# A change to a kernel

A Trainium2 kernel in raw Bass. Each change is traced through the code before it is run; then its result is given, and at the end why.

## The inputs

From the reference program:

~~~python
D_MODEL = 1024
BATCH = 1
SEQ = 256
DEPTH = 2
CHUNK = 64
Q_BLOCK = 128
HEAD_DIM = 64
FOX_HEADS = 12
FOX_WIDTH = FOX_HEADS * HEAD_DIM
DIFF_HEADS = 6
DIFF_QK_WIDTH = DIFF_HEADS * 2 * HEAD_DIM
DIFF_V_DIM = 2 * HEAD_DIM
DIFF_V_WIDTH = DIFF_HEADS * DIFF_V_DIM
MEM_HEADS = 4
MEM_WIDTH = MEM_HEADS * HEAD_DIM
MEM_TOKENS = 256
MIX_WIDTH = FOX_WIDTH + MEM_WIDTH
ROPE_THETA = 500000.0
ROT_DIM = HEAD_DIM // 4
D_FF = 256 * ((8 * D_MODEL // 3 + 255) // 256)
N_EXPERTS = 8
TOP_K = 2
EXPERT_FF = 7 * D_MODEL // 2
N_A = DEPTH // 2
N_B = DEPTH - N_A
N_DENSE = (DEPTH + 1) // 2
N_MOE = DEPTH // 2
EPS = 1e-5
MAX_START = 4096
kernel_name = "yoco_fox_diffattn_mem_moe_trunk"
_drawn_inputs = setup_inputs
def setup_inputs(seed: int = 0) -> dict:
    key = jax.random.key(seed)
    ks = jax.random.split(key, 26)
    f32 = jnp.float32
    def w(k, shape, fan_in):
        return jax.random.normal(k, shape, f32) * (fan_in ** -0.5)
    def gain(k, shape):
        return 1.0 + 0.02 * jax.random.normal(k, shape, f32)
    start = jax.random.randint(ks[2], (BATCH, 1), 0, MAX_START, dtype=jnp.int32)
    positions = start + jnp.arange(SEQ, dtype=jnp.int32)[None, :]
    a_cols = 3 * FOX_WIDTH + FOX_HEADS + MEM_WIDTH
    return {
        "x": jax.random.normal(ks[0], (BATCH, SEQ, D_MODEL), f32),
        "mem": jax.random.normal(ks[1], (BATCH, MEM_TOKENS, D_MODEL), f32),
        "positions": positions,
        "mix_norm_g": gain(ks[3], (DEPTH, D_MODEL)),
        "ffn_norm_g": gain(ks[4], (DEPTH, D_MODEL)),
        "mem_norm_g": gain(ks[5], (DEPTH, D_MODEL)),
        "w_mem_kv": w(ks[6], (DEPTH, D_MODEL, 2 * MEM_WIDTH), D_MODEL),
        "w_out": w(ks[7], (DEPTH, MIX_WIDTH, D_MODEL), MIX_WIDTH),
        "w_in_a": w(ks[8], (N_A, D_MODEL, a_cols), D_MODEL),
        "b_forget": 0.1 * jax.random.normal(ks[9], (N_A, FOX_HEADS), f32),
        "w_q_b": w(ks[10], (N_B, D_MODEL, DIFF_QK_WIDTH + MEM_WIDTH), D_MODEL),
        "lambda_q1": 0.1 * jax.random.normal(ks[11], (N_B, HEAD_DIM), f32),
        "lambda_k1": 0.1 * jax.random.normal(ks[12], (N_B, HEAD_DIM), f32),
        "lambda_q2": 0.1 * jax.random.normal(ks[13], (N_B, HEAD_DIM), f32),
        "lambda_k2": 0.1 * jax.random.normal(ks[14], (N_B, HEAD_DIM), f32),
        "subln_g": gain(ks[15], (N_B, DIFF_V_DIM)),
        "kv_norm_g": gain(ks[16], (D_MODEL,)),
        "w_kv_shared": w(ks[17], (D_MODEL, DIFF_QK_WIDTH + DIFF_V_WIDTH), D_MODEL),
        "w_gate_up_dense": w(ks[18], (N_DENSE, D_MODEL, 2 * D_FF), D_MODEL),
        "w_down_dense": w(ks[19], (N_DENSE, D_FF, D_MODEL), D_FF),
        "w_router": w(ks[20], (N_MOE, D_MODEL, N_EXPERTS), D_MODEL),
        "w_gate_up_moe": w(ks[21], (N_MOE, N_EXPERTS, D_MODEL, 2 * EXPERT_FF), D_MODEL),
        "w_down_moe": w(ks[22], (N_MOE, N_EXPERTS, EXPERT_FF, D_MODEL), EXPERT_FF),
        "final_norm_g": gain(ks[23], (D_MODEL,)),
    }
def setup_inputs(seed=0):
    import zlib
    import numpy as np
    out = dict(_drawn_inputs(seed))
    spreads = {}
    factors = {'mem_norm_g': 5.764,
     'subln_g': 18.918,
     'kv_norm_g': 2.936,
     'final_norm_g': 8.448,
     'ffn_norm_g': 3.191}
    for name, (base, spread) in spreads.items():
        noise = np.random.default_rng([zlib.crc32(name.encode()), seed]).standard_normal(out[name].shape)
        drawn = base * np.exp(spread * noise) if base else spread * noise
        out[name] = __import__('jax').numpy.asarray(drawn.astype(out[name].dtype))
    for name, factor in factors.items():
        out[name] = (out[name] * factor).astype(out[name].dtype)
    return out
~~~

## The kernel

This version passes the check below. Parts that the changes do not touch are left out, as marked.

~~~python
import math
from contextlib import ExitStack
import concourse.bass as bass
from concourse import mybir
import numpy as np
P = 128
F32, F32R, BF16 = mybir.dt.float32, mybir.dt.float32r, mybir.dt.bfloat16
I32, U32 = mybir.dt.int32, mybir.dt.uint32
ALU, ACT, AX = mybir.AluOpType, mybir.ActivationFunctionType, mybir.AxisListType
D, SEQ, MEM = 1024, 256, 256
KC = D // P
NT = SEQ // P
HD = 64
FOX_H, DIFF_H, MEM_H = 12, 6, 4
FOX_W, MEM_W = FOX_H * HD, MEM_H * HD
DV = 2 * HD
# ... lines 17 to 20 left out
EPS = 1e-5
# ... lines 22 to 24 left out
UNIT = 2048
RAW, SPLIT = 6, 3
AHEAD = 4
WIDE = 256
PROJ = ([("mk", 0), ("mv", 0), ("qm", 0)]
# ... lines 30 to 34 left out
P_QM, P_A, P_OUT0, P_M1, P_KV, P_OUT1, P_END = 2, 3, 12, 16, 18, 28, 32
# ... lines 36 to 42 left out
EXTRAS = [U_MOE + MOE_UNITS * (N_EXP - 1) + pos for pos in (2, 8, 14, 20)]
TB_USES = (["T0", "oneT"] + [f"T{j}" for j in range(1, 6)] + ["gather0", "gather1", "T6"]
           + [f"back{i}" for i in range(4)])
TB = len(TB_USES)
# ... lines 47 to 53 stand in the diff
HEADS0 = [("mem", h) for h in range(MEM_H)] + [("fox", h) for h in range(FOX_H)]
N0 = len(HEADS0)
DENSE0 = [[(4, 0), (4, 1)], [(5, 0), (5, 1)], [(6, 0), (6, 1)], [(7, 0), (7, 1)], [(8, 0)], [(8, 1)], [(9, 0)], [(9, 1)],
# ... lines 57 to 75 left out
    return [p for p, c in DENSE0[s] if c == 1]
def takes(p):
    return sum(what != "rows" for what, _ in PROJ[:p + 1])
# ... lines 79 to 85 stand in the diff
    return c in EXTRAS
def ring(c):
    return c - sum(x < c for x in EXTRAS)
# ... lines 89 to 96 left out
def proj_bank(p):
    if p < P_OUT0:
        return 4 + p % 3
    return 4 + (p - P_M1 if p < P_KV else (p - P_KV) % 3)
# ... lines 101 to 130 left out
def build(nc, x, mem, positions, mix_norm_g, ffn_norm_g, mem_norm_g, w_mem_kv, w_out, w_in_a, b_forget, w_q_b,
          lambda_q1, lambda_k1, lambda_q2, lambda_k2, subln_g, kv_norm_g, w_kv_shared, w_gate_up_dense,
          w_down_dense, w_router, w_gate_up_moe, w_down_moe, final_norm_g, out):
    with ExitStack() as ctx:
        def sb(name, shape, dt=F32):
            return ctx.enter_context(nc.sbuf_tensor(name, shape, dt))
        def sem(name):
            return ctx.enter_context(nc.semaphore(name))
        raw = sb("raw", [P, RAW, UNIT])
        whi = sb("whi", [P, SPLIT, UNIT], F32R)
        wlo = sb("wlo", [P, SPLIT, UNIT], F32R)
        X = sb("X", [P, NT, D])
        hn = sb("hn", [P, NT, D])
        gain = sb("gain", [P, D])
        op_hi = [sb(f"op_hi{i}", [P, KC, SEQ], F32R) for i in range(2)]
        op_lo = [sb(f"op_lo{i}", [P, KC, SEQ], F32R) for i in range(2)]
        tok = sb("tok", [P, NT, D])
        attn = sb("attn", [P, len(EXTRAS) - 1, UNIT])
        def part(i, lo, hi, chunks):
            return attn[:, i, lo:hi].rearrange("p (c n) -> p c n", c=chunks)
        qT, kT, v = part(0, 0, 2 * FOX_W, 6), part(1, 0, 2 * FOX_W, 6), part(2, 0, 2 * FOX_W, NT)
        qmT = part(0, 2 * FOX_W, UNIT, 2)
# ... lines 153 to 159 stand in the diff
        h2T_hi = [sb(f"h2T_hi{i}", [P, 512], F32R) for i in range(2)]
        h2T_lo = [sb(f"h2T_lo{i}", [P, 512], F32R) for i in range(2)]
        gate_act, h2 = prob[0:2], probT[0:2]
        slot_oh = sb("slot_oh", [P, NT, P], F32R)
        slot_ohT = sb("slot_ohT", [P, SEQ], F32R)
        mix_gain = attn[:, 2, 0:D]
        small_T = prob[3][0:FOX_H, 0:SEQ]
        spare = [prob[0], prob[1], prob[2], probT[0]]
        xT = [prob[1], prob[2], prob[3], probT[1]]
        spare6 = [prob[0], probT[0], prob[0], probT[0]]
        xg_hi, xg_lo = op_hi[1][:, :, 0:P], op_lo[1][:, :, 0:P]
        ye_hi, ye_lo = op_hi[1][:, :, P:2 * P], op_lo[1][:, :, P:2 * P]
        ident = sb("ident", [P, P])
        ident_bf = sb("ident_bf", [P, P], BF16)
        upper = sb("upper", [P, SEQ])
# ... lines 175 to 191 left out
        ang = sb("ang", [P, 3, NT, HALF])
        cosv = sb("cosv", [P, NT, HALF])
# ... lines 194 to 199 stand in the diff
        fg = sb("fg", [P, 3, NT, FOX_H])
        ncum = sb("ncum", [P, SEQ + P], F32R)
# ... lines 202 to 230 left out
        bank = [ctx.enter_context(nc.psum_tensor(f"bank{i}", [P, 512], F32)) for i in range(8)]
        raw_in = [sem(f"raw_in{i}") for i in range(RAW)]
        extra_in = [sem(f"extra_in{i}") for i in range(len(EXTRAS))]
# ... lines 234 to 240 stand in the diff
        gain_out = sem("gain_out")
        mem_gain_in = sem("mem_gain_in")
# ... lines 243 to 252 left out
        norm_ss, norm_var, norm_std = sem("norm_ss"), sem("norm_var"), sem("norm_std")
# ... lines 254 to 257 left out
        hn_ready = sem("hn_ready")
        tr_ready = sem("tr_ready")
        fill_hi = sem("fill_hi")
        fill_lo = sem("fill_lo")
# ... lines 262 to 304 left out
        def proj_source(p):
            what, i = PROJ[p]
            c = WIDE * i
            if what in ("mk", "mv"):
                c = MEM_W * (what == "mv")
                return mem_kv_v[i][:, :, c:c + WIDE]
            if what in ("q", "k", "v"):
                c += FOX_W * "qkv".index(what)
                return in_a_v[:, :, c:c + WIDE]
            if what == "qm" and i == 0:
                return in_a_v[:, :, 3 * FOX_W + FOX_H:3 * FOX_W + FOX_H + MEM_W]
            if what == "qm":
                return q_b_v[:, :, FOX_W:FOX_W + MEM_W]
            if what == "rows":
                return out_v[p >= P_KV][:, 2 * i:2 * i + 2, :]
            if what == "kd":
                return kv_v[:, :, c:c + WIDE]
            if what == "vd":
                return kv_v[:, :, FOX_W + c:FOX_W + c + WIDE]
            return q_b_v[:, :, c:c + WIDE]
        def wide(t3, slot):
            return t3[:, slot, :].rearrange("p (k n) -> p k n", k=KC)
        def head_cols(p):
            what, i = PROJ[p]
# ... lines 329 to 340 left out
        def _(sp):
            def load(c, turns, src, shape):
                if is_extra(c):
                    i = EXTRAS.index(c)
                    sp.wait_ge(o_tr, 3)
                    dst, landed = extra_slot[i].rearrange("p (k n) -> p k n", k=shape), extra_in[i]
                else:
                    r = ring(c)
                    if not (isinstance(turns, int) and r + RAW * turns < RAW):
                        sp.wait_ge(lo_ready, unit_at(r - RAW) + RAW * turns + 1)
                    dst, landed = raw[:, r % RAW, :].rearrange("p (k n) -> p k n", k=shape), raw_in[r % RAW]
# ... lines 352 to 361 stand in the diff
                    src = down_v[:, bass.ds(2 * (j + moved), 2), :]
                    return load(c, turns, src, 2)
                col = (D_FF if kind == "U" else 0) + WIDE * (j + moved)
                load(c, turns, gu_v[:, :, bass.ds(col, WIDE)], KC)
# ... lines 366 to 375 left out
            def expert_loads(ps):
                def expert(e, extra=False):
# ... lines 378 to 381 left out
                    def go(kind, j):
                        for a in range(2):
                            c = base + moe_pos(kind, j, a)
                            if kind == "D":
                                src = dn_e[:, 4 * j + 2 * a:4 * j + 2 * a + 2, :]
                            else:
                                col = (E_FF if kind == "U" else 0) + 512 * j
                                src = gu_e[:, 4 * a:4 * a + 4, col:col + 512]
# ... lines 390 to 404 left out
            flag = load_flag(sp)
            with sp.If(flag == 1):
                sp.wait_ge(x_added, 4 + 2 * NT)
                sp.dma_start(hn[:], hn_rows.rearrange("(t p) d -> p t d", p=P)).then_inc(hn_again, 16)
# ... lines 409 to 415 stand in the diff
        def _(pool):
            gains = [mem_norm_g[0], mix_norm_g[0], mem_norm_g[1], ffn_norm_g[0], kv_norm_g, mix_norm_g[1],
                     ffn_norm_g[1], final_norm_g]
            def load_gain(n, applied):
                pool.wait_ge(hn_ready, applied)
                g = gains[n].rearrange("(a d) -> a d", a=1)
                pool.dma_start(gain[:], g.to_broadcast([P, D])).then_inc(gain_in, 16)
            g = nc.gpsimd
            g.memset(ones_row, 1.0).then_inc(ones_ready, 1)
            g.memset(ident[:], 0.0).then_inc(masks, 1)
# ... lines 426 to 434 left out
            g.affine_select(out=upper[:], in_=upper[:], compare_op=ALU.is_ge, fill=0.0, base=0,
                            pattern=[[1, SEQ]], channel_multiplier=-1).then_inc(masks, 1)
# ... lines 437 to 442 left out
            g.tensor_copy(ident_bf[:], ident[:]).then_inc(masks, 1)
# ... lines 444 to 453 left out
            smalls = [
                (small_w[:], in_a_v[:, :, 3 * FOX_W:3 * FOX_W + FOX_H]),
                (b_f[:], b_forget[0:1, :].to_broadcast([P, FOX_H])),
                (subln[:], subln_g[0:1, :].to_broadcast([P, DV])),
                (pos_i[:], positions[0].rearrange("(t p) -> p t", p=P)),
            ] + [(lam_v[:, i, :], l[0:1, :].to_broadcast([P, HD]))
# ... lines 460 to 472 stand in the diff
            pool.wait_ge(cum_ready, 1)
            g.iota(slot_no[:], pattern=[[1, SEQ]], base=1, channel_multiplier=0,
                   allow_small_or_imprecise_dtypes=True).then_inc(slots_ready, 1)
            g.iota(tok_f[:], pattern=[[P, NT], [0, 2]], base=0, channel_multiplier=1,
# ... lines 477 to 483 stand in the diff
                for h in range(2):
                    cols = slice(512 * h, 512 * (h + 1))
# ... lines 486 to 498 stand in the diff
            for e in range(1, N_EXP):
                pool.wait_ge(rows_out, e)
# ... lines 501 to 515 left out
        def _(act):
            a = nc.scalar
            own = [0]
            def step(ins):
                own[0] += 1
                ins.then_inc(act_step, 1)
                act.wait_ge(act_step, own[0])
            def split_hi(c, turns=0):
                if is_extra(c):
                    src = extra_slot[EXTRAS.index(c)]
                    act.wait_ge(extra_in[EXTRAS.index(c)], 16)
                else:
                    r = ring(c)
                    src = raw[:, r % RAW, :]
                    act.wait_ge(raw_in[r % RAW], (r // RAW + 1) * 16 + turns * 16)
                if not (isinstance(turns, int) and c + RAW * turns < SPLIT):
                    act.wait_ge(unit_used, c + RAW * turns - SPLIT + 1)
                a.copy(whi[:, c % SPLIT, :], src).then_inc(hi_ready, 1)
            def sqrt_table():
                a.activation(warm[:], warm[:], ACT.Sqrt)
            def square_piece(t, cols, i, dst=spare):
                return a.activation(dst[2 * t + i][:], X[:, t, cols], ACT.Square, accum_out=ss_part[:, t, i:i + 1])
# ... lines 538 to 551 stand in the diff
                if q % 2:
                    ins.then_inc(norm_ss, 1)
            def sum_norm(n, ready, base):
                for q in range(3):
                    sum_squares(q, ready, base)
                norm_sqrt(n, 0)
                sum_squares(3, ready, base)
                norm_sqrt(n, 1)
            def norm_fill_hi(n, parts=range(4)):
                buf = op_hi[FILL_BUF[NORM_FILL[n]]]
                for g in parts:
                    act.wait_ge(tr_ready, 4 * n + g + 1)
# ... lines 564 to 581 stand in the diff
            act.wait_ge(small_in, 16 * N_SMALL)
            a.copy(small_hi[:], small_w[:]).then_inc(small_hi_ready, 1)
            a.activation(warm[:], warm[:], ACT.Exp)
            split_until(5)
            def exp0(s):
# ... lines 587 to 590 left out
                for t, c0, c1 in spans_of(HEADS0[s][0]):
                    ins = a.activation(pr[:, c0:c1], b[:, c0:c1], ACT.Exp, bias=negm[:, s, t:t + 1],
                                       accum_out=rsum[:, s, t:t + 1])
                ins.then_inc(exp_done, 1)
            def copy0(s):
# ... lines 596 to 599 left out
                a.copy(probT[s % 2][:, 0:w], bank[2][:, 0:w]).then_inc(pT_out, 1)
            def pair_hi0(pr):
                act.wait_ge(pv_ready, 2 * pr + 2)
                a.copy(op_hi[FILL_BUF[2]][:, pair_chunk(pr), :],
                       bank[3][:, 0:SEQ]).then_inc(fill_hi, 1)
# ... lines 605 to 860 left out
        def _(dve):
            d = nc.vector
            own = [0]
            def step(ins):
                own[0] += 1
                ins.then_inc(dve_step, 1)
                dve.wait_ge(dve_step, own[0])
            def split_lo(c, turns=0):
                dve.wait_ge(hi_ready, c + RAW * turns + 1)
# ... lines 870 to 876 stand in the diff
            def norm_mean(n, t, parts=0):
                dve.wait_ge(norm_ss, norm_count(n, t))
                if parts:
                    step(d.tensor_reduce(stat[:, n, 0, t:t + 1], ss_part[:, t, 0:parts], AX.X, ALU.add))
                d.tensor_scalar(stat[:, n, 1, t:t + 1], stat[:, n, 0, t:t + 1], 1.0 / D, EPS, ALU.mult,
                                ALU.add).then_inc(norm_var, 1)
            def norm_scale(n, t):
# ... lines 884 to 891 stand in the diff
                    dve.wait_ge(mix_gain_in, 16)
                else:
# ... lines 894 to 900 stand in the diff
                norm_mean(n, 0)
                norm_scale(n, 0)
                apply_gain(n, src, n, 0, 0)
                norm_mean(n, 1)
                apply_gain(n, src, n, 0, 1)
                norm_scale(n, 1)
                for h in range(2):
                    apply_gain(n, src, n, 1, h)
            def sum_norm(n, banks, ready, counts, done):
                for q in range(4):
                    if q == 3:
                        norm_mean(n, 0, 2)
                    t, cols = q // 2, slice(512 * (q % 2), 512 * (q % 2 + 1))
                    dve.wait_ge(ready[q], counts[q])
                    d.tensor_tensor(X[:, t, cols], X[:, t, cols], bank[banks + q][:], ALU.add).then_inc(done, 1)
# ... lines 916 to 922 left out
            def norm_fill_lo(n, parts=range(4)):
                f = NORM_FILL[n]
                hi, lo = op_hi[FILL_BUF[f]], op_lo[FILL_BUF[f]]
                for g in parts:
                    t, h = g // 2, g % 2
                    dve.wait_ge(fill_hi, int(FILL[f]) - 3 + g)
                    d.tensor_tensor(lo[:, 4 * h:4 * h + 4, t * P:(t + 1) * P],
                                    bank[g][:].rearrange("p (c n) -> p c n", c=4),
                                    hi[:, 4 * h:4 * h + 4, t * P:(t + 1) * P].bitcast(F32),
                                    ALU.subtract).then_inc(fill_lo, 1)
            def take(p):
                what, i = PROJ[p]
# ... lines 935 to 941 stand in the diff
                elif what == "q":
                    ins = d.tensor_scalar(qT[:, 2 * i:2 * i + 2, :], b2, SCALE, None, ALU.mult)
                elif what == "k":
                    ins = d.tensor_copy(kT[:, 2 * i:2 * i + 2, :], b2)
                elif what in ("v", "vd"):
                    ins = d.tensor_copy(v[:, :, cols], b2)
                elif what == "qm":
                    ins = d.tensor_scalar(qmT[:], b2, SCALE, None, ALU.mult)
                elif what == "kd":
                    ins = d.tensor_copy(head_cols(p), b2)
# ... lines 952 to 962 stand in the diff
            split_until(4)
            dve.wait_ge(small_hi_ready, 1)
            d.tensor_tensor(small_lo[:], small_w[:], small_hi[:].bitcast(F32), ALU.subtract).then_inc(small_lo_ready, 1)
            split_until(5)
            def lambda_dots():
                dve.wait_ge(small_in, 16 * N_SMALL)
                lam4 = lam_v.rearrange("p (a b) n -> p a b n", a=2)
                step(d.tensor_tensor(lam4[:, :, 0, :], lam4[:, :, 0, :], lam4[:, :, 1, :], ALU.mult))
                d.tensor_reduce(lam[:, 0:2], lam4[:, :, 0, :], AX.X, ALU.add).then_inc(lam_ready, 1)
# ... lines 972 to 979 left out
            def forget_logs():
                dve.wait_ge(fl_ln, 1)
                dve.wait_ge(fl_sum, 1)
                d.scalar_tensor_tensor(out=fg[:, 2], in0=fg[:, 0], scalar=0.0, in1=fg[:, 1], op0=ALU.min,
                                       op1=ALU.subtract).then_inc(logf_ready, 1)
# ... lines 985 to 989 left out
            def angles_start():
                dve.wait_ge(small_in, 16 * N_SMALL)
# ... lines 992 to 1491 left out
            def final_gain(t, h):
                cols = slice(512 * h, 512 * (h + 1))
                d.scalar_tensor_tensor(out=hn[:, t, cols], in0=X[:, t, cols], scalar=stat[:, 7, 3, t:t + 1],
                                       in1=gain[:, cols], op0=ALU.mult, op1=ALU.mult).then_inc(hn_ready, 1)
# ... lines 1496 to 1514 left out
        def _(pe):
            m = nc.tensor
            def product(dst, pairs, start=True, stop=True):
                n = len(pairs)
                for i, ((sh, sl), (mh, ml)) in enumerate(pairs):
                    m.matmul(dst, sh, mh, start=start and i == 0, stop=False)
# ... lines 1521 to 1554 stand in the diff
                if p < P_KV:
                    f = FILL_BUF[fill_of(p)]
                hi, lo = op_hi[f], op_lo[f]
                u = unit_of(p)
                if 0 in parts:
                    if p < P_KV:
                        pe.wait_ge(fill_lo, int(FILL[fill_of(p)]))
                    pe.wait_ge(lo_ready, u + 1)
                    if P_A <= p < P_OUT0:
                        pe.wait_ge(proj_out, takes(p - 3))
                    elif P_M1 <= p < P_KV:
                        pe.wait_ge(x_out, p - P_M1 + 1)
                    elif p >= P_KV + 3:
                        pe.wait_ge(proj_out, takes(p - 3))
                wh, wl = wide(whi, u % SPLIT), wide(wlo, u % SPLIT)
                b = bank[proj_bank(p)]
                for c in parts:
                    dst = b[:, WIDE * c:WIDE * (c + 1)]
                    sl = slice(P * c, P * (c + 1))
                    if what in ("mk", "q", "k", "qm"):
                        last = product(dst, [((wh[:, k, sl], wl[:, k, sl]), (hi[:, k, :], lo[:, k, :]))
                                             for k in range(KC)])
                    else:
                        last = product(dst, [((hi[:, k, sl], lo[:, k, sl]), (wh[:, k, :], wl[:, k, :]))
                                             for k in range(KC)])
                if 1 in parts:
                    last.then_inc(unit_used, 1)
            def out_rows(p, parts=(0, 1), between=None):
# ... lines 1583 to 1585 left out
                if 0 in parts:
                    pe.wait_ge(lo_ready, u + 1)
                    if p < P_KV:
                        pe.wait_ge(fill_lo, int(FILL[1]) + 2 * (p - P_OUT0) + 2)
                    else:
                        pe.wait_ge(fill_lo, int(FILL[5]) + p - P_OUT1 + 2)
                    if first:
                        pe.wait_ge(proj_out, takes(p - (2 if p < P_KV else 1)))
# ... lines 1594 to 1714 left out
            def values1_pair(i):
                h = HEADS1[i][1]
                pe.wait_ge(pT_out, R1 + i + 2)
                if h:
                    pe.wait_ge(fill_lo, int(FILL[5]) + 1)
# ... lines 1720 to 1726 left out
            def values1(i):
# ... lines 1728 to 1730 left out
                if h == 0:
                    pe.wait_ge(fill_lo, int(FILL[5]) + 2)
                else:
                    pe.wait_ge(o_out, h)
                if h % 2 == 0:
                    pe.wait_ge(proj_out, takes(PROJ.index(("vd", h // 2))))
                cols = slice(DV * h, DV * (h + 1))
                m.matmul(b[:, 0:P], pT[:, 0:P], v[:, 0, cols], start=True, stop=True)
                m.matmul(b[:, P:2 * P], pT[:, P:2 * P], v[:, 0, cols], start=True, stop=False)
                m.matmul(b[:, P:2 * P], pT[:, 2 * P:3 * P], v[:, 1, cols], start=False, stop=True).then_inc(pv_ready, 1)
            def head_transposes(dst, chunk):
                for c in range(2):
                    for t in range(NT):
                        last = m.transpose(dst[:, SEQ * c + P * t:SEQ * c + P * (t + 1)], chunk(t, c), ident[:])
                return last
            def heads_T(j):
                src = head_cols(PROJ.index((("kd", "qd")[j % 2], j // 2)))
# ... lines 1748 to 1750 left out
                head_transposes(bank[7], lambda t, c: src[:, t, P * c:P * (c + 1)]).then_inc(qk_tr, 1)
            def head_pair_T(pr):
# ... lines 1753 to 1755 left out
                head_transposes(bank[OT_BANK[pr]], lambda t, c: tok[:, t, DV * (2 * pr + c):DV * (2 * pr + c + 1)]
                                ).then_inc(o_tr, 1)
# ... lines 1758 to 1764 stand in the diff
                        last = m.transpose(b[:, P * c:P * (c + 1)], src[:, t, P * k:P * (k + 1)], ident[:])
                    last.then_inc(tr_ready, 1)
            def forget_cum():
                pe.wait_ge(logf_ready, 1)
                pe.wait_ge(consts, 1)
                b = bank[7]
# ... lines 1771 to 1790 stand in the diff
            project(P_A)
            score0_pair(0)
# ... lines 1793 to 1813 left out
            pe.wait_ge(fill_lo, int(FILL[4]))
            pe.wait_ge(proj_out, takes(P_M1))
            hi, lo = op_hi[FILL_BUF[4]], op_lo[FILL_BUF[4]]
            def ffn_up(kind, j, it=0):
                c = U_FFN + ffn_pos(kind, j)
                pe.wait_ge(lo_ready, c + RAW * it + 1)
                wh, wl = wide(whi, c % SPLIT), wide(wlo, c % SPLIT)
                b = bank[4 + 2 * (j % 2) + (kind == "U")]
                for c2 in range(2):
                    sl = slice(P * c2, P * (c2 + 1))
                    last = product(b[:, WIDE * c2:WIDE * (c2 + 1)],
                                   [((wh[:, k, sl], wl[:, k, sl]), (hi[:, k, :], lo[:, k, :])) for k in range(KC)])
                last.then_inc(unit_used, 1)
            def ffn_down(j, it=0, moved=0, first=False, final=False, parts=(0, 1), between=None):
                c = U_FFN + ffn_pos("D", j)
                if 0 in parts:
                    pe.wait_ge(h2_lo, j + 1 + moved)
                    pe.wait_ge(lo_ready, c + RAW * it + 1)
# ... lines 1832 to 1946 left out
            def experts_pe(ps):
# ... lines 1948 to 1953 left out
                def one_pass(dst, st_hi, st_lo, mv_hi, mv_lo, start, stop):
                    m.matmul(dst, st_hi, mv_hi, start=start, stop=False)
                    return m.matmul(dst, st_lo, mv_lo, start=False, stop=stop)
# ... lines 1957 to 2006 left out
                def expert(e, first=False, final=False):
# ... lines 2008 to 2031 left out
                    def h2_transposes(j):
# ... lines 2033 to 2050 left out
                        last.then_inc(tb_ready, 1)
                    for j in range(MOE_STEPS):
# ... lines 2053 to 2062 left out
                        if j == 5 and ps == 0 and not final:
                            pe.wait_ge(tok_ready, 1)
                            pe.wait_ge(oh_ready, e + 2)
                            for t in range(NT):
                                last = m.matmul(bank[2][:, 0:2], slot_oh[:, t, :], tok_id[:, t, :], start=t == 0,
                                                stop=t == NT - 1)
                            last.then_inc(rows_ready, 1)
# ... lines 2070 to 2090 left out
                    down(MOE_STEPS - 1, 0)
                    down(MOE_STEPS - 1, 1)
                if ps:
# ... lines 2094 to 2100 stand in the diff
                    expert(e)
                expert(N_EXP - 1, final=True)
# ... lines 2103 to 2127 left out
~~~

## The check

Each version is built for the chip and then run in the instruction-level simulator with its race detector on. The run must end, and the outputs must be finite and agree with the reference within bounds. A version can fail by a data race, a semaphore race, a deadlock, NaN or inf, wrong values, a read of memory that it has not written, or a refusal by the build. The simulator fills memory that was never written with NaN and refuses most reads of bytes that still belong to an earlier tile. The race detector takes semaphore waits and drains, with what follows from them, as order. Queue order serves between TensorE's matmuls and transposes, except in the row-tile case below; on another engine it does not order a compute instruction's write after an earlier compute instruction's read, whatever the distance. It also counts as data races, when nothing orders them, two engines on one PSUM bank and 32-partition quadrant, reads included; two matmuls from different row tiles of one tiling mode into one bank and quadrant; and two Pool instructions in which different Q7 cores both read or both write the same 16 partitions, the cores being counted from each operand's start partition. A wait on an engine's compute instruction covers its earlier compute instructions. Most reads of SBUF or PSUM bytes last written under another tensor's name are refused, padding included.

## Change 1, to the kernel above

~~~diff
--- before.py
+++ after.py
@@ -47,7 +47,7 @@
 TB_USES0 = [f"T{j}" for j in range(6)] + ["gather0", "gather1", "T6"]
 TB0 = len(TB_USES0)
 TB_PASS0 = 2 + TB0 * N_EXP - 2 + 5
-FILL = list(np.cumsum([4, 4, 8, 4, 4, 8, 5]))
+FILL = list(np.cumsum([8, 4, 8, 4, 4, 8, 5]))
 NORM_FILL = [0, 1, 3, 4, 5, 5]
 FILL_BUF = [0, 1, 0, 1, 0, 1, 1]
 KV_BUF, MIX_BUF = 1, 0
@@ -79,7 +79,7 @@
 def pair_chunk(pr):
     return 6 + pr if pr < 2 else pr - 2
 def norm_count(n, t):
-    return 2 * [0, 1, 3, 4, 6, 7].index(n) + t + 1
+    return 2 * [1, 3, 4, 6, 7].index(n) + t + 1
 def unit_of(p):
     return p if p < P_KV else U_KV + p - P_KV
 def is_extra(c):
@@ -153,7 +153,7 @@
         mkT = [sb("mkT0", [P, 2, MEM]), part(1, 2 * FOX_W, UNIT, 2)]
         mv = [sb("mv0", [P, 2, MEM_W]), part(2, 2 * FOX_W, UNIT, 2)]
         extra_slot = [attn[:, i, :] for i in range(len(EXTRAS) - 1)] + [tok[:].rearrange("p t d -> p (t d)")]
-        gain_row = [gain[0:1, :], attn[0:1, 2, 0:D]]
+        mem_gain_rows, mix_gain_row = attn[0:KC, 0, 0:P], attn[0:1, 2, 0:D]
         prob = [sb(f"prob{i}", [P, 512]) for i in range(AHEAD)]
         probT = [sb(f"probT{i}", [P, 512]) for i in range(2)]
         ones_row = probT[0][0:1, 0:P]
@@ -194,6 +194,7 @@
         sinv = sb("sinv", [P, NT, HALF])
         turn = sb("turn", [P, NT, HALF])
         rot = tok[:, :, FOX_W + DV:D].rearrange("p t (a h n) -> p a t h n", a=4, h=4)
+        mem_g = sb("mem_g", [P, KC])
         stat = sb("stat", [P, 8, 4, NT])
         ss_part = sb("ss_part", [P, NT, 4])
         warm = sb("warm", [P, 1])
@@ -234,7 +235,11 @@
         hi_ready = sem("hi_ready")
         lo_ready = sem("lo_ready")
         unit_used = sem("unit_used")
-        x_in, small_in = sem("x_in"), sem("small_in")
+        x_in, small_in = [sem(f"x_in{t}") for t in range(NT)], sem("small_in")
+        first_in, first_hi, first_lo = sem("first_in"), sem("first_hi"), sem("first_lo")
+        mem_g_tr, mem_g_out = sem("mem_g_tr"), sem("mem_g_out")
+        mem_ss, mem_var, mem_std = sem("mem_ss"), sem("mem_var"), sem("mem_std")
+        mem_scale_ready, mem_rows_ready = sem("mem_scale_ready"), sem("mem_rows_ready")
         mem_in = [sem(f"mem_in{t}") for t in range(NT)]
         gain_row_in = [sem(f"gain_row_in{n}") for n in range(2)]
         ones_ready = sem("ones_ready")
@@ -352,10 +357,14 @@
                 sp.dma_start(dst, src).then_inc(landed, 16)
             for t in range(NT):
                 sp.dma_start(tok[:, t, :], mem[0, P * t:P * (t + 1), :]).then_inc(mem_in[t], 16)
-            for p in range(P_KV):
+            for a, landed in ((0, first_in), (1, raw_in[0])):
+                sp.dma_start(wide(raw, 0)[:, 4 * a:4 * a + 4, :],
+                             proj_source(0)[:, 4 * a:4 * a + 4, :]).then_inc(landed, 16)
+            load(unit_of(1), 0, proj_source(1), KC)
+            for t in range(NT):
+                sp.dma_start(X[:, t, :], x[0, P * t:P * (t + 1), :]).then_inc(x_in[t], 16)
+            for p in range(2, P_KV):
                 load(unit_of(p), 0, proj_source(p), 2 if PROJ[p][0] == "rows" else KC)
-                if p == 0:
-                    sp.dma_start(X[:], x[0].rearrange("(t p) d -> p t d", p=P)).then_inc(x_in, 16)
             def ffn_load(kind, j, turns=0, moved=0):
                 c = U_FFN + ffn_pos(kind, j)
                 if kind == "D":
@@ -409,7 +418,7 @@
                 expert_loads(1)
             for g in range(2 * NT):
                 t, cols = g // 2, slice(512 * (g % 2), 512 * (g % 2 + 1))
-                sp.wait_ge(hn_ready, 29 + g)
+                sp.wait_ge(hn_ready, 25 + g)
                 sp.dma_start(out[0, P * t:P * (t + 1), cols], hn[:, t, cols]).then_inc(out_done, 16)
             sp.wait_ge(out_done, 16 * 2 * NT)
         @block.gpsimd
@@ -460,13 +469,13 @@
                  for i, l in enumerate((lambda_q1, lambda_k1, lambda_q2, lambda_k2))]
             assert len(smalls) == N_SMALL
             pool.wait_ge(raw_in[2], 16)
-            pool.wait_ge(x_in, 16)
+            for t in range(NT):
+                pool.wait_ge(x_in[t], 16)
             with nc.allow_non_contiguous_dma("small columns"):
                 for dst, src in smalls:
                     pool.dma_start(dst, src).then_inc(small_in, 16)
-            pool.wait_ge(gain_out, 2)
             pool.dma_start(gain[:], mem_norm_g[1:2, :].to_broadcast([P, D])).then_inc(mem_gain_in, 16)
-            load_gain(3, 12)
+            load_gain(3, 8)
             with nc.allow_non_contiguous_dma("small columns"):
                 pool.dma_start(router_w[:], rows(w_router[0])).then_inc(router_in, 16)
                 pool.dma_start(router_g[:], ffn_norm_g[1].rearrange("(k p) -> p k", p=P)).then_inc(router_in, 16)
@@ -477,7 +486,7 @@
                    allow_small_or_imprecise_dtypes=True).then_inc(slots_ready, 1)
             pool.wait_ge(pv_ready, N0)
             pool.dma_start(mix_gain, mix_norm_g[1:2, :].to_broadcast([P, D])).then_inc(mix_gain_in, 16)
-            load_gain(4, 16)
+            load_gain(4, 12)
             pool.wait_ge(mix_gain_in, 16)
             pool.wait_ge(gain_in, 16 * 2)
             for n, dst, g1 in ((4, hn, gain[:]), (5, tok, mix_gain)):
@@ -486,13 +495,13 @@
                     pool.wait_ge(x_added, 3 + h)
                     g.tensor_tensor(dst[:, 1, cols], X[:, 1, cols], g1[:, cols], ALU.mult).then_inc(kv_gained, 1)
             pool.wait_ge(kv_gained, 4)
-            load_gain(6, 22)
+            load_gain(6, 18)
             pool.wait_ge(gain_in, 16 * 3)
             for t in range(NT):
                 pool.wait_ge(x_out, 6 + 2 * t)
                 g.tensor_tensor(hn[:, t, :], X[:, t, :], gain[:], ALU.mult).then_inc(hn_gained, 1)
             pool.wait_ge(hn_gained, NT)
-            load_gain(7, 28)
+            load_gain(7, 24)
             for t in range(NT):
                 pool.dma_start(hn_rows[P * t:P * (t + 1), :], hn[:, t, :]).then_inc(hn_saved, 16)
             pool.wait_ge(hn_saved, 16 * NT)
@@ -538,14 +547,18 @@
             def norm_sqrt(n, t):
                 act.wait_ge(norm_var, norm_count(n, t))
                 a.activation(stat[:, n, 2, t:t + 1], stat[:, n, 1, t:t + 1], ACT.Sqrt).then_inc(norm_std, 1)
-            def norm_squares(n, src, ready):
-                if n:
-                    act.wait_ge(tr_ready, 4 * n)
-                for t in range(NT):
-                    act.wait_ge(ready[min(t, len(ready) - 1)], 16)
-                    a.activation(hn[:, t, :], src[:, t, :], ACT.Square,
-                                 accum_out=stat[:, n, 0, t:t + 1]).then_inc(norm_ss, 1)
-                    norm_sqrt(n, t)
+            def squares(n, src, t, landed, done):
+                act.wait_ge(landed, 16)
+                a.activation(hn[:, t, :], src[:, t, :], ACT.Square,
+                             accum_out=stat[:, n, 0, t:t + 1]).then_inc(done, 1)
+            def mem_sqrt(t):
+                act.wait_ge(mem_var, t + 1)
+                a.activation(stat[:, 0, 2, t:t + 1], stat[:, 0, 1, t:t + 1], ACT.Sqrt).then_inc(mem_std, 1)
+            def mem_fill_hi(chunks):
+                for c in chunks:
+                    act.wait_ge(tr_ready, c // 2 + 1)
+                    a.activation(op_hi[FILL_BUF[0]][:, c, :], bank[c // 2][:, SEQ * (c % 2):SEQ * (c % 2 + 1)],
+                                 ACT.Copy, scale=mem_g[:, c:c + 1]).then_inc(fill_hi, 1)
             def sum_squares(q, ready, base, dst=spare):
                 act.wait_ge(ready, base + q + 1)
                 ins = square_piece(q // 2, slice(512 * (q % 2), 512 * (q % 2 + 1)), q % 2, dst)
@@ -564,18 +577,27 @@
                     t, h = g // 2, g % 2
                     a.copy(buf[:, 4 * h:4 * h + 4, t * P:(t + 1) * P],
                            bank[g][:].rearrange("p (c n) -> p c n", c=4)).then_inc(fill_hi, 1)
-            def split_until(n, state=[0]):
+            def split_until(n, state=[1]):
                 while state[0] < n:
                     split_hi(unit_of(state[0]))
                     state[0] += 1
-            for n, g in enumerate((mem_norm_g, mix_norm_g)):
-                act.dma_start(gain_row[n], g[0:1, :]).then_inc(gain_row_in[n], 16)
+            act.dma_start(mem_gain_rows, mem_norm_g[0].rearrange("(k p) -> k p", p=P)).then_inc(gain_row_in[0], 16)
+            act.dma_start(mix_gain_row, mix_norm_g[0:1, :]).then_inc(gain_row_in[1], 16)
             act.wait_ge(ident_ready, 1)
             sqrt_table()
-            norm_squares(0, tok, mem_in)
-            split_until(1)
-            norm_fill_hi(0)
-            norm_squares(1, X, [x_in])
+            squares(0, tok, 0, mem_in[0], mem_ss)
+            act.wait_ge(mem_g_out, 1)
+            mem_fill_hi(range(0, 4))
+            act.wait_ge(first_in, 16)
+            a.copy(whi[:, 0, 0:UNIT // 2], raw[:, 0, 0:UNIT // 2]).then_inc(hi_ready, 1)
+            mem_fill_hi(range(4, KC))
+            squares(0, tok, 1, mem_in[1], mem_ss)
+            for t in range(NT):
+                mem_sqrt(t)
+            split_until(2)
+            for t in range(NT):
+                squares(1, X, t, x_in[t], norm_ss)
+                norm_sqrt(1, t)
             split_until(3)
             norm_fill_hi(1)
             split_until(4)
@@ -870,7 +892,7 @@
                 src = extra_slot[EXTRAS.index(c)] if is_extra(c) else raw[:, ring(c) % RAW, :]
                 d.tensor_tensor(wlo[:, c % SPLIT, :], src, whi[:, c % SPLIT, :].bitcast(F32),
                                 ALU.subtract).then_inc(lo_ready, 1)
-            def split_until(n, state=[0]):
+            def split_until(n, state=[1]):
                 while state[0] < n:
                     split_lo(unit_of(state[0]))
                     state[0] += 1
@@ -884,8 +906,8 @@
                 dve.wait_ge(norm_std, norm_count(n, t))
                 step(d.reciprocal(stat[:, n, 3, t:t + 1], stat[:, n, 2, t:t + 1]))
             def apply_gain(n, src, of, t, h):
-                if n < 2:
-                    dve.wait_ge(gain_out, 2 * n + h + 1)
+                if n == 1:
+                    dve.wait_ge(gain_out, h + 1)
                 elif n == 2:
                     dve.wait_ge(mem_gain_in, 16)
                 elif n == 5:
@@ -894,7 +916,7 @@
                     dve.wait_ge(gain_in, 16 * (n - 2 if n < 5 else n - 3))
                 dst = tok if n == 5 else hn
                 cols = slice(512 * h, 512 * (h + 1))
-                g = bank[4 + 2 * n + h][:] if n < 2 else mix_gain[:, cols] if n == 5 else gain[:, cols]
+                g = bank[6 + h][:] if n == 1 else mix_gain[:, cols] if n == 5 else gain[:, cols]
                 d.scalar_tensor_tensor(out=dst[:, t, cols], in0=src[:, t, cols], scalar=stat[:, of, 3, t:t + 1],
                                        in1=g, op0=ALU.mult, op1=ALU.mult).then_inc(hn_ready, 1)
             def norm_dve(n, src):
@@ -935,7 +957,14 @@
                 dve.wait_ge(unit_used, unit_of(p) + 1)
                 b2 = bank[proj_bank(p)][:].rearrange("p (c n) -> p c n", c=2)
                 cols = slice(WIDE * i, WIDE * (i + 1))
-                if what == "mk":
+                if p == 0:
+                    dve.wait_ge(mem_rows_ready, 1)
+                    ins = d.tensor_tensor(mkT[0][:], b2, bank[0][:, 0:MEM].unsqueeze(1).to_broadcast([P, 2, MEM]),
+                                          ALU.mult)
+                elif p == 1:
+                    ins = d.tensor_tensor(mv[0][:], b2, stat[:, 0, 3, :].unsqueeze(2).to_broadcast([P, 2, MEM_W]),
+                                          ALU.mult)
+                elif what == "mk":
                     ins = d.tensor_copy(mkT[i][:], b2)
                 elif what == "mv":
                     ins = d.tensor_copy(mv[i][:], b2)
@@ -952,11 +981,37 @@
                 else:
                     ins = d.tensor_scalar(head_cols(p), b2, SCALE, None, ALU.mult)
                 ins.then_inc(proj_out, 1)
-            norm_dve(0, tok)
-            split_until(1)
-            norm_fill_lo(0)
+            def mem_fill_lo(chunks):
+                for c in chunks:
+                    dve.wait_ge(fill_hi, c + 1)
+                    d.scalar_tensor_tensor(out=op_lo[FILL_BUF[0]][:, c, :],
+                                           in0=bank[c // 2][:, SEQ * (c % 2):SEQ * (c % 2 + 1)],
+                                           scalar=mem_g[:, c:c + 1], in1=op_hi[FILL_BUF[0]][:, c, :].bitcast(F32),
+                                           op0=ALU.mult, op1=ALU.subtract).then_inc(fill_lo, 1)
+            def first_split_lo(a, done):
+                cols = slice(UNIT // 2 * a, UNIT // 2 * (a + 1))
+                dve.wait_ge(*((first_hi, 1) if a else (hi_ready, 1)))
+                d.tensor_tensor(wlo[:, 0, cols], raw[:, 0, cols], whi[:, 0, cols].bitcast(F32),
+                                ALU.subtract).then_inc(done, 1)
+            def mem_scale():
+                for t in range(NT):
+                    dve.wait_ge(mem_ss, t + 1)
+                    d.tensor_scalar(stat[:, 0, 1, t:t + 1], stat[:, 0, 0, t:t + 1], 1.0 / D, EPS, ALU.mult,
+                                    ALU.add).then_inc(mem_var, 1)
+                dve.wait_ge(mem_std, NT)
+                d.reciprocal(stat[:, 0, 3, :], stat[:, 0, 2, :]).then_inc(mem_scale_ready, 1)
+            dve.wait_ge(mem_g_tr, 1)
+            d.tensor_copy(mem_g[:], bank[7][:, 0:KC]).then_inc(mem_g_out, 1)
+            dve.wait_ge(mem_g_out, 1)
+            mem_fill_lo(range(0, 4))
+            dve.wait_ge(raw_in[0], 16)
+            d.tensor_copy(whi[:, 0, UNIT // 2:UNIT], raw[:, 0, UNIT // 2:UNIT]).then_inc(first_hi, 1)
+            mem_fill_lo(range(4, KC))
+            first_split_lo(0, first_lo)
+            first_split_lo(1, lo_ready)
+            mem_scale()
+            split_until(2)
             norm_dve(1, X)
-            split_until(2)
             norm_fill_lo(1)
             split_until(3)
             take(0)
@@ -1521,34 +1576,96 @@
                     m.matmul(dst, sh, ml, start=False, stop=False)
                     last = m.matmul(dst, sl, mh, start=False, stop=stop and i == n - 1)
                 return last
-            def norm_transposes(n):
-                if n and n != 2:
+            def norm_transposes(n, parts=range(4)):
+                if n != 2:
                     pe.wait_ge(fill_lo, int(FILL[NORM_FILL[n] - 1]))
-                for g in range(4):
+                for g in parts:
                     t, h = g // 2, g % 2
                     if n == 2 and g == 3:
                         pe.wait_ge(fill_lo, int(FILL[2]))
-                    pe.wait_ge(hn_ready, 4 * n + g + 1)
+                    pe.wait_ge(hn_ready, 4 * n + g - 3)
                     for c in range(4):
                         k = 4 * h + c
                         last = m.transpose(bank[g][:, P * c:P * (c + 1)], hn[:, t, P * k:P * (k + 1)], ident[:])
                     last.then_inc(tr_ready, 1)
+            def mem_gain_transpose():
+                pe.wait_ge(gain_row_in[0], 16)
+                m.transpose(bank[7][:, 0:KC], mem_gain_rows, ident[0:KC, 0:KC]).then_inc(mem_g_tr, 1)
+            def mem_transposes():
+                for t in range(NT):
+                    pe.wait_ge(mem_in[t], 16)
+                    for c in range(KC):
+                        c0 = SEQ * (c % 2) + P * t
+                        last = m.transpose(bank[c // 2][:, c0:c0 + P], tok[:, t, P * c:P * (c + 1)], ident[:])
+                        if t == NT - 1 and c % 2:
+                            last.then_inc(tr_ready, 1)
+            def mem_rows():
+                pe.wait_ge(mem_scale_ready, 1)
+                for t in range(NT):
+                    last = m.matmul(bank[0][:, P * t:P * (t + 1)], stat[:, 0, 3, t:t + 1].to_broadcast([P, P]),
+                                    ident[:], start=t == 0, stop=t == NT - 1)
+                last.then_inc(mem_rows_ready, 1)
             def project_first():
-                u, b = unit_of(0), bank[proj_bank(0)]
+                b = bank[proj_bank(0)]
                 hi, lo = op_hi[FILL_BUF[0]], op_lo[FILL_BUF[0]]
-                wh, wl = wide(whi, u % SPLIT), wide(wlo, u % SPLIT)
-                sl, dst = slice(0, P), b[:, 0:WIDE]
-                pe.wait_ge(hi_ready, u + 1)
-                pe.wait_ge(fill_hi, int(FILL[0]))
-                for k in range(KC):
-                    m.matmul(dst, wh[:, k, sl], hi[:, k, :], start=k == 0, stop=False)
-                pe.wait_ge(lo_ready, u + 1)
-                for k in range(KC):
-                    m.matmul(dst, wl[:, k, sl], hi[:, k, :], start=False, stop=False)
-                pe.wait_ge(fill_lo, int(FILL[0]))
-                for k in range(KC):
-                    m.matmul(dst, wh[:, k, sl], lo[:, k, :], start=False, stop=k == KC - 1)
-                project(0, (1,))
+                wh, wl = wide(whi, 0), wide(wlo, 0)
+                def one_pass(w, x, half, start=False, stop=False):
+                    for k in range(4 * half, 4 * half + 4):
+                        for c in range(2):
+                            last = m.matmul(b[:, WIDE * c:WIDE * (c + 1)], w[:, k, P * c:P * (c + 1)], x[:, k, :],
+                                            start=start and k == c == 0, stop=stop and k == KC - 1)
+                    return last
+                pe.wait_ge(hi_ready, 1)
+                pe.wait_ge(fill_hi, 4)
+                one_pass(wh, hi, 0, start=True)
+                pe.wait_ge(fill_lo, 4)
+                one_pass(wh, lo, 0)
+                pe.wait_ge(first_hi, 1)
+                pe.wait_ge(fill_hi, KC)
+                one_pass(wh, hi, 1)
+                pe.wait_ge(fill_lo, KC)
+                one_pass(wh, lo, 1)
+                pe.wait_ge(first_lo, 1)
+                one_pass(wl, hi, 0)
+                pe.wait_ge(lo_ready, 1)
+                one_pass(wl, hi, 1, stop=True).then_inc(unit_used, 1)
+            def project_mem_values():
+                b = bank[proj_bank(1)]
+                hi, lo = op_hi[FILL_BUF[0]], op_lo[FILL_BUF[0]]
+                wh, wl = wide(whi, 1), wide(wlo, 1)
+                def one_pass(x, w, t, start=False, stop=False):
+                    for k in range(KC):
+                        last = m.matmul(b[:, WIDE * t:WIDE * (t + 1)], x[:, k, P * t:P * (t + 1)], w[:, k, :],
+                                        start=start and k == 0, stop=stop and k == KC - 1)
+                    return last
+                pe.wait_ge(hi_ready, 2)
+                one_pass(hi, wh, 0, start=True)
+                one_pass(hi, wh, 1)
+                one_pass(lo, wh, 0)
+                one_pass(lo, wh, 1)
+                norm_transposes(1, (0, 1))
+                pe.wait_ge(lo_ready, 2)
+                one_pass(hi, wl, 0)
+                norm_transposes(1, (2, 3))
+                one_pass(hi, wl, 1, stop=True).then_inc(unit_used, 1)
+            def project_mem_queries():
+                b = bank[proj_bank(P_QM)]
+                hi, lo = op_hi[FILL_BUF[1]], op_lo[FILL_BUF[1]]
+                wh, wl = wide(whi, P_QM), wide(wlo, P_QM)
+                def one_pass(w, x, start=False, stop=False):
+                    for c in range(2):
+                        for k in range(KC):
+                            last = m.matmul(b[:, WIDE * c:WIDE * (c + 1)], w[:, k, P * c:P * (c + 1)], x[:, k, :],
+                                            start=start and k == c == 0, stop=stop and k == KC - 1)
+                    return last
+                pe.wait_ge(hi_ready, 3)
+                pe.wait_ge(fill_hi, int(FILL[1]))
+                one_pass(wh, hi, start=True)
+                pe.wait_ge(fill_lo, int(FILL[1]))
+                one_pass(wh, lo)
+                mem_rows()
+                pe.wait_ge(lo_ready, 3)
+                one_pass(wl, hi, stop=True).then_inc(unit_used, 1)
             def project(p, parts=(0, 1)):
                 what, _ = PROJ[p]
                 f = KV_BUF if what in ("kd", "vd") else MIX_BUF
@@ -1758,7 +1875,7 @@
             def tile_transposes(n, t):
                 src = (hn, tok)[n - 4]
                 for h in range(2):
-                    pe.wait_ge(hn_ready, 16 + 4 * t + 2 * (n - 4) + h + 1)
+                    pe.wait_ge(hn_ready, 12 + 4 * t + 2 * (n - 4) + h + 1)
                     b = bank[TR_BANK1[n - 4][t] + h]
                     for c in range(4):
                         k = 4 * h + c
@@ -1771,20 +1888,20 @@
                 m.matmul(b[0:FOX_H, SEQ:2 * SEQ], fg[:, 2, 0, :], upper[:], start=True, stop=False)
                 m.matmul(b[0:FOX_H, SEQ + P:2 * SEQ], fg[:, 2, 1, :], upper[:, 0:P], start=False,
                          stop=True).then_inc(cum_ready, 1)
-            def spread_gain(n):
-                pe.wait_ge(gain_row_in[n], 16)
+            def spread_gain():
+                pe.wait_ge(gain_row_in[1], 16)
+                pe.wait_ge(mem_g_out, 1)
                 for h in range(2):
-                    m.matmul(bank[4 + 2 * n + h][:], ones_row, gain_row[n][:, 512 * h:512 * (h + 1)], start=True,
+                    m.matmul(bank[6 + h][:], ones_row, mix_gain_row[:, 512 * h:512 * (h + 1)], start=True,
                              stop=True).then_inc(gain_out, 1)
             pe.wait_ge(ones_ready, 1)
-            spread_gain(0)
             pe.wait_ge(ident_ready, 1)
-            norm_transposes(0)
-            spread_gain(1)
+            mem_gain_transpose()
+            mem_transposes()
+            spread_gain()
             project_first()
-            norm_transposes(1)
-            project(1)
-            project(P_QM)
+            project_mem_values()
+            project_mem_queries()
             pe.wait_ge(small_lo_ready, 1)
             pe.wait_ge(small_hi_ready, 1)
             small_product(bank[7], 1, 0, FOX_H).then_inc(flT_ready, 1)
@@ -2094,7 +2211,7 @@
                     pe.wait_ge(hn_again, 16)
                 else:
                     keep_busy(3)
-                    pe.wait_ge(hn_ready, 28)
+                    pe.wait_ge(hn_ready, 24)
                 gather([[(oh_ready, ob + 1)], []])
                 expert(0, first=True)
                 with pe.Fori(1, N_EXP - 1) as e:
~~~

### Trace

1. Hunks in the diff's order.
- `FILL`: first entry 4→8, so the cumulative values are 8, 12, 20, 24, 28, 36, 41.
- `norm_count` drops norm 0.
- `gain_row` becomes `mem_gain_rows` (attn partitions 0-7, slot 0) and `mix_gain_row` (attn slot 2).
- New tensor `mem_g` [128, 8]. `x_in` is split per tile; new semaphores cover the first unit and the memory norm.
- SP: unit 0 loads in two halves (`first_in`, `raw_in[0]`), then unit 1, X by tile, and units 2 onward. The output wait becomes 25+g.
- Pool: waits on both `x_in`, drops `gain_out`, and lowers the gain counts by 4.
- ACT: `squares`, `mem_sqrt`, `mem_fill_hi` by chunk, the first half of `whi` unit 0, `split_until` from 1.
- DVE: `apply_gain` bank 6+h, rescaling in `take(0)` and `take(1)`, `mem_fill_lo` by chunk, the second half of `whi` unit 0, `first_split_lo`, `mem_scale`.
- PE: gain transpose into bank 7, raw memory transposes into banks 0-3, `mem_rows` in bank 0, three special projections in banks 4, 5 and 6, `spread_gain` into 6 and 7, and lowered `hn_ready` counts.

2. Loads. `raw_in[0]` gets 16 from the second half only, and `first_in` gets 16 from the first. ACT waits `first_in` before `raw[:, 0, 0:UNIT // 2]`; DVE waits `raw_in[0]` for the other half. The next use of ring slot 0 waits for 32 on `raw_in[0]`, reached by 16 + 16. Its reload waits `lo_ready` 1, raised by `first_split_lo(1, lo_ready)`, which covers the earlier DVE reads. ACT's read precedes `hi_ready` 1, on which DVE waited.

3. Counts of `hi_ready` and `lo_ready`. The ACT copy makes `hi_ready` 1, and `split_hi(1)` makes it 2. `lo_ready` is 1 after unit 0 and 2 after unit 1. Both `split_until` functions start at 1, so nothing is counted twice. Unit 3 reuses `whi` slot 0 only after `unit_used` 1, raised by the last pass of `project_first` after its waits on `first_hi`, `first_lo` and `lo_ready`.

4. Could the start deadlock? PE needs `ones_ready`, `ident_ready`, `gain_row_in[0]` and `mem_in`. ACT needs `mem_g_out`, from DVE after `mem_g_tr`. `spread_gain` waits `mem_g_out` 1 before writing bank 7. DVE `mem_scale` waits `mem_ss` 2, which ACT raises after `mem_fill_hi(range(4, KC))`, and that loop needs nothing later from DVE. ACT `mem_sqrt` waits `mem_var`, then DVE waits `mem_std` 2. DVE `split_until(2)` needs `hi_ready` 2, raised before ACT starts the X squares. No cycle appears.

5. PSUM in `mem_transposes`. Tile 0 fills columns 0:128 and 256:384 of banks 0-3; tile 1 fills the remaining quarters. `tr_ready` rises only at t=1, odd c, so it goes 1, 2, 3, 4 as banks 0, 1, 2, 3 complete. PE is finished with bank c//2 before ACT's `act.wait_ge(tr_ready, c // 2 + 1)` passes. PE against the readers is closed.

6. ACT against DVE on those same banks. ACT chunk c reads `bank[c // 2][:, SEQ * (c % 2):...]` and raises `fill_hi` to c+1. DVE chunk c does `dve.wait_ge(fill_hi, c + 1)` and reads the same `bank[c // 2]`.
- c=0: ACT reads bank 0 columns 0:256, and `fill_hi` becomes 1. DVE may now read bank 0 columns 0:256.
- c=1 on ACT: it waits `tr_ready` 1, already met, and reads bank 0 columns 256:512.

What orders DVE chunk 0 against ACT chunk 1? ACT would have to wait on `fill_lo`, or DVE on `fill_hi` 2. ACT's only wait in the loop is `tr_ready`, and DVE's wait is `fill_hi` 1. Both accesses cover all 128 partitions of bank 0.

7. Is some other chain in between? Before the loop ACT waits `mem_g_out` 1, which precedes all the DVE fill work. DVE reaches `mem_fill_lo` after its own wait on `mem_g_out`, so it sits ready when `fill_hi` reaches 1. ACT chunk 1 is the next ACT instruction after chunk 0. The two reads are therefore unordered, and also overlap in time. The same happens for c=2/3 on bank 1, and for c=4/5 and 6/7 on banks 2 and 3 as far as the waits go. The Trainium skill's PSUM page says that two engines on one bank and quadrant in the same cycle collide even when both read and even at disjoint columns. The check counts reads too. By contrast the retained `norm_fill_hi` reads a whole bank in one ACT instruction before its `fill_hi`, so its DVE partner has no second ACT read of that bank to meet. This is a finding.

8. Accumulation flags. `project_first` has start at k == c == 0 in bank 4, which clears the whole bank's bits; the c=1 columns then overwrite on first touch. The values in bank 5 and the queries in bank 6 follow the same pattern. `norm_transposes(1)` writes banks 0-3, after `fill_lo` 8 (FILL[0]), inside the bank 5 group, and touches no bank 5 bits.

9. Bank 6 and the gain. DVE reads the spread gain from banks 6 and 7 for norm 1. `project_mem_queries` waits `fill_hi` 12, which follows all four `hn_ready` increments, so bank 6 is free. `mem_rows` writes bank 0 after `fill_lo` 12, past both fill readers.

10. Algebra. Fill 0 holds the raw memory times the gain. `take(0)` multiplies by the per-token row in bank 0: a broadcast stationary reciprocal against `ident` gives that row on all partitions. That makes two PSUM inputs, `b2` and `bank[0]`, in one DVE `tensor_tensor`. The Trainium skill's PSUM page says at most one tensor input may come from PSUM and that the second reads as zeros without an error. That is a second suspicion, a wrong-value or build fault, though whether the builder or simulator models it is not shown. `take(1)` uses an SBUF scale, and DVE produced `stat[:, 0, 3]` under `mem_scale_ready`. DVE's own read there has PE's `mem_rows_ready` chain in `take(0)` before it.

11. Remaining counts. X norm transposes wait `hn_ready` 1 to 4. Later waits drop by 4 uniformly (29→25, 28→24, 16→12), matching the four removed increments. `mem_gain_in` may overwrite `gain` early because neither remaining gain row lives there.

12. Ranking. The step 6 race arises in the first fill, before any projection, and no printed wait closes it. The two-PSUM-input operand in `take(0)` is real on the chip; it could be a build refusal if the builder checks it, but no such check is shown. The forecast is a data race by PSUM bank conflict between ACT and DVE on bank 0, with the operand rule as the main rival.

Verdict before the run: it fails with a data race (chance of passing: 5 in 100).

### Result

The version was refused by the build.

~~~text
AssertionError: tensor_tensor: in0 and in1 cannot both be in PSUM; an instruction reads at most one non-scalar input from PSUM (copy one to SBUF first)
  line 2242, in kernel: build(nc, *args)
  line 882, in build: @block.vector
  line 1017, in _: take(0)
  line 962, in take: ins = d.tensor_tensor(mkT[0][:], b2, bank[0][:, 0:MEM].unsqueeze(1).to_broadcast([P, 2, MEM]),
~~~

## Trying a fix

Step 10 found it: at line 962, reached from `take(0)` at line 1017, `b2` is in0 and the `bank[0]` row in1, both in PSUM. One must reach SBUF first; `mkT[0]` can stage it. Step 6's bank conflict, hidden behind this refusal, is closed too.

~~~diff
--- before.py
+++ after.py
@@ -960,5 +960,7 @@
                 if p == 0:
                     dve.wait_ge(mem_rows_ready, 1)
-                    ins = d.tensor_tensor(mkT[0][:], b2, bank[0][:, 0:MEM].unsqueeze(1).to_broadcast([P, 2, MEM]),
+                    step(d.tensor_copy(mkT[0][:], b2))
+                    ins = d.tensor_tensor(mkT[0][:], mkT[0][:],
+                                          bank[0][:, 0:MEM].unsqueeze(1).to_broadcast([P, 2, MEM]),
                                           ALU.mult)
                 elif p == 1:
@@ -984,5 +986,5 @@
             def mem_fill_lo(chunks):
                 for c in chunks:
-                    dve.wait_ge(fill_hi, c + 1)
+                    dve.wait_ge(fill_hi, 2 * (c // 2) + 2)
                     d.scalar_tensor_tensor(out=op_lo[FILL_BUF[0]][:, c, :],
                                            in0=bank[c // 2][:, SEQ * (c % 2):SEQ * (c % 2 + 1)],
~~~

The product now has one PSUM input, and `step` orders the copy before the in-place multiply. `proj_out` still rises once and no SBUF is added. Vector waits for `fill_hi` 2, 4, 6 and 8, so ACT has left each bank; ACT needs no `fill_lo` there, so no cycle forms. What remains is the SBUF total and left-out lines whose counts of `hn_ready` or `fill_lo` might be stale. Chance of passing: 82 in 100.

The patched version stopped with an error in the simulator.

~~~text
RuntimeError: I-5591: start=False matmul into bank4 outside an open accumulation group in that PSUM bank (none started, already stopped, or the data belongs to another group): missing start=True?
~~~

### A second try, on top of the first

The run no longer shows the first refusal, so that cure held; a fault it hid now shows. The message names bank4, `proj_bank(0)`, and so points to `project_first`. There `start=start and k == c == 0` opens a group on columns 0:256 only, and c=1 goes on with start=False. In the last pass `stop=stop and k == KC - 1` stops at c=0, k=7, before c=1, k=7. The message does not say which of the two tripped; the change wrote both. `project_mem_queries` repeats them, while `project_mem_values` and `mem_rows` share one start between two column halves. A second start inside an open group would clear the first half's bits. Each half must therefore run start to stop before the next, as `project` does, which cures either reading.

~~~diff
--- before.py
+++ after.py
@@ -1606,5 +1606,5 @@
                 for t in range(NT):
                     last = m.matmul(bank[0][:, P * t:P * (t + 1)], stat[:, 0, 3, t:t + 1].to_broadcast([P, P]),
-                                    ident[:], start=t == 0, stop=t == NT - 1)
+                                    ident[:], start=True, stop=True)
                 last.then_inc(mem_rows_ready, 1)
             def project_first():
@@ -1612,24 +1612,25 @@
                 hi, lo = op_hi[FILL_BUF[0]], op_lo[FILL_BUF[0]]
                 wh, wl = wide(whi, 0), wide(wlo, 0)
-                def one_pass(w, x, half, start=False, stop=False):
+                def one_pass(w, x, half, c, start=False, stop=False):
                     for k in range(4 * half, 4 * half + 4):
-                        for c in range(2):
-                            last = m.matmul(b[:, WIDE * c:WIDE * (c + 1)], w[:, k, P * c:P * (c + 1)], x[:, k, :],
-                                            start=start and k == c == 0, stop=stop and k == KC - 1)
+                        last = m.matmul(b[:, WIDE * c:WIDE * (c + 1)], w[:, k, P * c:P * (c + 1)], x[:, k, :],
+                                        start=start and k == 0, stop=stop and k == KC - 1)
                     return last
-                pe.wait_ge(hi_ready, 1)
-                pe.wait_ge(fill_hi, 4)
-                one_pass(wh, hi, 0, start=True)
-                pe.wait_ge(fill_lo, 4)
-                one_pass(wh, lo, 0)
-                pe.wait_ge(first_hi, 1)
-                pe.wait_ge(fill_hi, KC)
-                one_pass(wh, hi, 1)
-                pe.wait_ge(fill_lo, KC)
-                one_pass(wh, lo, 1)
-                pe.wait_ge(first_lo, 1)
-                one_pass(wl, hi, 0)
-                pe.wait_ge(lo_ready, 1)
-                one_pass(wl, hi, 1, stop=True).then_inc(unit_used, 1)
+                for c in range(2):
+                    pe.wait_ge(hi_ready, 1)
+                    pe.wait_ge(fill_hi, 4)
+                    one_pass(wh, hi, 0, c, start=True)
+                    pe.wait_ge(fill_lo, 4)
+                    one_pass(wh, lo, 0, c)
+                    pe.wait_ge(first_hi, 1)
+                    pe.wait_ge(fill_hi, KC)
+                    one_pass(wh, hi, 1, c)
+                    pe.wait_ge(fill_lo, KC)
+                    one_pass(wh, lo, 1, c)
+                    pe.wait_ge(first_lo, 1)
+                    one_pass(wl, hi, 0, c)
+                    pe.wait_ge(lo_ready, 1)
+                    last = one_pass(wl, hi, 1, c, stop=True)
+                last.then_inc(unit_used, 1)
             def project_mem_values():
                 b = bank[proj_bank(1)]
@@ -1643,10 +1644,10 @@
                 pe.wait_ge(hi_ready, 2)
                 one_pass(hi, wh, 0, start=True)
-                one_pass(hi, wh, 1)
                 one_pass(lo, wh, 0)
-                one_pass(lo, wh, 1)
                 norm_transposes(1, (0, 1))
                 pe.wait_ge(lo_ready, 2)
-                one_pass(hi, wl, 0)
+                one_pass(hi, wl, 0, stop=True)
+                one_pass(hi, wh, 1, start=True)
+                one_pass(lo, wh, 1)
                 norm_transposes(1, (2, 3))
                 one_pass(hi, wl, 1, stop=True).then_inc(unit_used, 1)
@@ -1655,18 +1656,20 @@
                 hi, lo = op_hi[FILL_BUF[1]], op_lo[FILL_BUF[1]]
                 wh, wl = wide(whi, P_QM), wide(wlo, P_QM)
-                def one_pass(w, x, start=False, stop=False):
-                    for c in range(2):
-                        for k in range(KC):
-                            last = m.matmul(b[:, WIDE * c:WIDE * (c + 1)], w[:, k, P * c:P * (c + 1)], x[:, k, :],
-                                            start=start and k == c == 0, stop=stop and k == KC - 1)
+                def one_pass(w, x, c, start=False, stop=False):
+                    for k in range(KC):
+                        last = m.matmul(b[:, WIDE * c:WIDE * (c + 1)], w[:, k, P * c:P * (c + 1)], x[:, k, :],
+                                        start=start and k == 0, stop=stop and k == KC - 1)
                     return last
                 pe.wait_ge(hi_ready, 3)
                 pe.wait_ge(fill_hi, int(FILL[1]))
-                one_pass(wh, hi, start=True)
-                pe.wait_ge(fill_lo, int(FILL[1]))
-                one_pass(wh, lo)
-                mem_rows()
-                pe.wait_ge(lo_ready, 3)
-                one_pass(wl, hi, stop=True).then_inc(unit_used, 1)
+                for c in range(2):
+                    one_pass(wh, hi, c, start=True)
+                    pe.wait_ge(fill_lo, int(FILL[1]))
+                    one_pass(wh, lo, c)
+                    if c == 0:
+                        mem_rows()
+                    pe.wait_ge(lo_ready, 3)
+                    last = one_pass(wl, hi, c, stop=True)
+                last.then_inc(unit_used, 1)
             def project(p, parts=(0, 1)):
                 what, _ = PROJ[p]
~~~

Every column half in banks 4, 5, 6 and 0 now opens its own group and stops it before the next start, so no start=False matmul falls outside one and no pending sum loses its bits. `unit_used` still rises once per unit, after all passes. Waits repeated for c=1 are already met and need nothing later. The run stopped early, so later races or counts in left-out lines stay possible. Chance of passing: 80 in 100.

The patched version passed the check.

The run confirms the patched version, not run on a chip. It cures the operand fault, and the group fault on either reading, but it adds more order than the chip needs. There "must therefore run start to stop" is false: one start may serve two halves with disjoint columns. On the chip the first try's flags were already sound, so the second try answers only the simulator's group check. By the message's wording a stop moved to the last matmul should satisfy that check too. `project_first` no longer overlaps c=1's early passes with the waits for later halves. No run tested alone the wait `2 * (c // 2) + 2` or the edits to `project_mem_values` and `mem_rows`.

## Why change 1 failed

The deciding rule is in the message and on the Trainium skill's PSUM page: a VectorE instruction takes at most one tensor input from PSUM, and pointer scalars do not count. `unsqueeze` and `to_broadcast` change the access pattern, not the memory or that status. Before the change `mkT[0]` was filled by `d.tensor_copy(mkT[i][:], b2)`, with one input.

The second fault is one of grouping in the simulator: by the message, a matmul with start=False here must find a group open in its bank. In `project_first` the stop came at c=0, k=7, with c=1, k=7 still to come; in `project_mem_queries` it came before all of a pass's c=1 matmuls. That the early stop tripped the check, and not the shared start, is inferred from the words "in that PSUM bank". The shared start is sound by the PSUM page: it clears the bank's bits, and disjoint columns are overwritten at first touch. There the stop flag has no observable effect on the chip. Before the change `project` gave each column half its own start and stop.

On a chip. The build refuses this version, so no program exists and nothing reaches a chip.

The trace in hindsight. Step 10 found the operand: "That makes two PSUM inputs, `b2` and `bank[0]`, in one DVE `tensor_tensor`", and cited the rule. The wrong call was in step 12, which put the race first because no builder check was shown. The check's list of failures includes a refusal by the build, and a refusal comes before any race can be seen. That the builder checks the operands was shown only by the message.

Step 6 is not contradicted: `dve.wait_ge(fill_hi, c + 1)` lets DVE read bank 0 while ACT reads it for chunk 1. No run reported that race: the build refused the failing version, and the first try already carried the new wait. The patched version waits `2 * (c // 2) + 2`, which orders DVE after both ACT reads of a bank, so it does not have that fault.

Step 8 settled only the start flag. It never looked at `stop=stop and k == KC - 1`, which in `project_first` and `project_mem_queries` is true for both c. The first try's run then stopped at a matmul into bank4 outside an open group. That try's forecast named only the SBUF total and left-out lines as what remained, though these stop flags were printed.

To carry over. When a change moves a scale factor into PSUM and multiplies it with a matmul result on VectorE, list the memory of every non-scalar input: two in PSUM is an illegal operand, and a build refusal is met before any race. When column halves share one start, check the stop flag as well: by the message, the simulator refuses a start=False matmul that finds its bank's group already stopped, though the flag has no observable effect on the chip.
